# A change to a kernel

A Trainium2 kernel in raw Bass. Each change is traced through the code before it is run; then its result is given, and at the end why.

## The inputs

From the reference program:

~~~python
D_MODEL = 1024
BATCH = 1
SEQ = 1024
DEPTH = 1
MEM_LEN = 256
D_MIX = D_MODEL
GLA_WIDTH = D_MIX // 2
GLA_HEADS = 4
GLA_DV = GLA_WIDTH // GLA_HEADS
GLA_DK = GLA_DV // 2
GLA_KEY_WIDTH = GLA_HEADS * GLA_DK
GATE_RANK = 16
GATE_TAU = 16.0
CHUNK = 64
CONV_WIDTH = D_MIX - GLA_WIDTH
CONV_KERNEL = 31
IN_SIZES = (GLA_KEY_WIDTH, GLA_KEY_WIDTH, GLA_WIDTH, GLA_WIDTH, GATE_RANK, GATE_RANK, 2 * CONV_WIDTH)
IN_WIDTH = sum(IN_SIZES)
XATTN_HEADS = 4
XATTN_DH = D_MODEL // XATTN_HEADS
N_EXPERTS = 32
TOP_K = 4
D_FF_EXPERT = D_MODEL
SWIGLU_ALPHA = 1.702
SWIGLU_LIMIT = 7.0
MOE_BLOCK = 128
RMS_EPS = 1e-6
LN_EPS = 1e-5
kernel_name = "hybrid_gla_conformer_moe_encoder"
_drawn_inputs = setup_inputs
def setup_inputs(seed: int = 0) -> dict:
    key = jax.random.key(seed)
    ks = jax.random.split(key, 32)
    f32 = jnp.float32
    nrm = lambda k, shape, s: jax.random.normal(k, shape, f32) * s
    L = DEPTH
    return {
        "x": nrm(ks[0], (BATCH, SEQ, D_MODEL), 1.0),
        "mem": nrm(ks[1], (BATCH, MEM_LEN, D_MODEL), 1.0),
        "norm_mix_g": 1.0 + nrm(ks[2], (L, D_MODEL), 0.02),
        "w_in": nrm(ks[3], (L, D_MODEL, IN_WIDTH), D_MODEL ** -0.5),
        "gate_w2_fwd": nrm(ks[4], (L, GATE_RANK, GLA_KEY_WIDTH), GATE_RANK ** -0.5),
        "gate_b_fwd": nrm(ks[5], (L, GLA_KEY_WIDTH), 0.1),
        "gate_w2_bwd": nrm(ks[6], (L, GATE_RANK, GLA_KEY_WIDTH), GATE_RANK ** -0.5),
        "gate_b_bwd": nrm(ks[7], (L, GLA_KEY_WIDTH), 0.1),
        "gla_norm_g": 1.0 + nrm(ks[8], (L, GLA_DV), 0.02),
        "conv_w": nrm(ks[9], (L, CONV_KERNEL, CONV_WIDTH), CONV_KERNEL ** -0.5),
        "conv_b": nrm(ks[10], (L, CONV_WIDTH), 0.02),
        "conv_ln_g": 1.0 + nrm(ks[11], (L, CONV_WIDTH), 0.02),
        "conv_ln_b": nrm(ks[12], (L, CONV_WIDTH), 0.02),
        "w_out": nrm(ks[13], (L, D_MIX, D_MODEL), D_MIX ** -0.5),
        "norm_xattn_g": 1.0 + nrm(ks[14], (L, D_MODEL), 0.02),
        "norm_mem_g": 1.0 + nrm(ks[15], (L, D_MODEL), 0.02),
        "xattn_wq": nrm(ks[16], (L, D_MODEL, D_MODEL), D_MODEL ** -0.5),
        "xattn_wk": nrm(ks[17], (L, D_MODEL, D_MODEL), D_MODEL ** -0.5),
        "xattn_wv": nrm(ks[18], (L, D_MODEL, D_MODEL), D_MODEL ** -0.5),
        "xattn_wo": nrm(ks[19], (L, D_MODEL, D_MODEL), D_MODEL ** -0.5),
        "norm_ffn_g": 1.0 + nrm(ks[20], (L, D_MODEL), 0.02),
        "router_w": nrm(ks[21], (L, D_MODEL, N_EXPERTS), D_MODEL ** -0.5),
        "router_b": nrm(ks[22], (L, N_EXPERTS), 0.01),
        "exp_w_up": nrm(ks[23], (L, N_EXPERTS, D_MODEL, 2 * D_FF_EXPERT), D_MODEL ** -0.5),
        "exp_b_up": nrm(ks[24], (L, N_EXPERTS, 2 * D_FF_EXPERT), 0.02),
        "exp_w_down": nrm(ks[25], (L, N_EXPERTS, D_FF_EXPERT, D_MODEL), D_FF_EXPERT ** -0.5),
        "exp_b_down": nrm(ks[26], (L, N_EXPERTS, D_MODEL), 0.02),
        "final_norm_g": 1.0 + nrm(ks[27], (D_MODEL,), 0.02),
    }
def setup_inputs(seed=0):
    import zlib
    import numpy as np
    out = dict(_drawn_inputs(seed))
    spreads = {}
    factors = {'norm_xattn_g': 4.807,
     'norm_mem_g': 3.534,
     'exp_b_up': 5.799,
     'exp_b_down': 17.812,
     'final_norm_g': 9.719,
     'norm_ffn_g': 3.727,
     'router_b': 6.42}
    for name, (base, spread) in spreads.items():
        noise = np.random.default_rng([zlib.crc32(name.encode()), seed]).standard_normal(out[name].shape)
        drawn = base * np.exp(spread * noise) if base else spread * noise
        out[name] = __import__('jax').numpy.asarray(drawn.astype(out[name].dtype))
    for name, factor in factors.items():
        out[name] = (out[name] * factor).astype(out[name].dtype)
    return out
~~~

## The kernel

This version passes the check below. Parts that the changes do not touch are left out, as marked.

~~~python
from contextlib import ExitStack
import concourse.bass as bass
from concourse import mybir
F = mybir.dt.float32
FR = mybir.dt.float32r
BF = mybir.dt.bfloat16
I32 = mybir.dt.int32
U32 = mybir.dt.uint32
U8 = mybir.dt.uint8
ALU = mybir.AluOpType
ACT = mybir.ActivationFunctionType
X = mybir.AxisListType.X
P = 128
S = 1024
D = 1024
KT = D // P
TT = S // P
# ... lines 18 to 28 left out
XDH = D // XH
E = 32
TOPK = 4
FF = 1024
ALPHA, LIMIT = 1.702, 7.0
RMS_EPS, LN_EPS = 1e-6, 1e-5
Q0, K0, V0, R0 = 0, GK, 2 * GK, 2 * GK + GW
# ... lines 36 to 45 stand in the diff
BASE = 16512
def build(nc, A):
    with ExitStack() as ctx:
        def sb(name, shape, dt, kib):
            return nc.alloc_sbuf_tensor_at(name, shape, dt, offset=BASE + int(kib * KIB))
        def sem(name):
            return ctx.enter_context(nc.semaphore(name))
        arena = ctx.enter_context(nc.sbuf_tensor("arena", [P, 212800], U8))
        assert arena is not None
        PS = ctx.enter_context(nc.psum_tensor("PS", [P, 8, 512], F))
# ... lines 56 to 63 left out
        EX = sb("EX", [P, 2, S], F, 48)
# ... lines 65 to 68 left out
        xres = sb("xres", [P, TT, D], F, 64)
# ... lines 70 to 105 left out
        ones = sb("ones", [P, P], F, 197.5)
        before = sb("before", [P, P], F, 198)
        masks = sb("masks", [P, 7, P], U8, 198.5)
        W2 = sb("W2", [2 * RANK, 2, GK], F, 199.5)
        PV = sb("PV", [P, 64], F, 201.5)
        CWT = sb("CWT", [P, TAPS * CT], F, 201.75)
        ngb = sb("ngb", [P, GDV], F, 202.25)
        st8 = sb("st8", [P, 4, 32], F, 202.75)
# ... lines 114 to 119 left out
        pid = sb("pid", [P, 8], F, 205.5)
        iot = sb("iot", [P, P], F, 206)
# ... lines 122 to 127 left out
        IX = sb("IX", [P, TT, 8], U32, 107.25)
        IXf = sb("IXf", [P, TT, 8], F, 107.5)
        gsum = sb("gsum", [P, 2, TT], F, 107.75)
        OH = sb("OH", [P, TT, TOPK, E], F, 108)
        M = sb("M", [P, TT, E], F, 112)
# ... lines 133 to 142 stand in the diff
        di = sb("di", [P, 3, TT * TOPK], I32, 141)
        df = sb("df", [P, 3, TT * TOPK], F, 141.5)
        Mb = sb("Mb", [P, TT, E], BF, 142)
        onesb = sb("onesb", [P, P], BF, 142.5)
        beforeb = sb("beforeb", [P, P], BF, 142.75)
# ... lines 148 to 157 stand in the diff
        pmi = sb("pmi", [P, 2], I32, 200.6875)
        SEL = sb("SEL", [P, P], BF, 200.75)
        vt = sb("vt", [P, 4, NV], F, 201)
        NRAW, NSPL = 4, 4
        raw = sb("raw", [P, NRAW, 4, 512], F, 0)
# ... lines 163 to 168 left out
        xs = sb("xs", [P, 2, D], F, 160)
        glu = sb("glu", [P, 2, 512], F, 168)
        sgm = sb("sgm", [P, 2, 512], F, 172)
# ... lines 172 to 183 stand in the diff
        s_w2z = sem("w2_zeroed")
        s_pvt = sem("vectors_transposed")
# ... lines 186 to 218 left out
        s_rpar, s_ffg, s_h3s = sem("router_loaded"), sem("final_gain_loaded"), sem("h3_stored")
        s_h3e, s_lgp, s_lg, s_top, s_rt = (
            sem(n) for n in ("h3_turned_out", "logit_product", "logits", "top8", "routing_step"))
        s_gx, s_rk, s_rg, s_oh, s_tm, s_gdt, s_gde, s_bd, s_bdr = (
            sem(n) for n in ("gate_exp", "rank_product", "r_gated", "row_onehot", "token_map_product",
                             "gates_turned", "gates_turned_out", "bias_down_product", "bias_down_added"))
        s_bup, s_tab, s_rmi = sem("bias_parts"), sem("tables_ready"), sem("partition_ids")
        s_raw = [sem(f"expert_chunk_loaded{i}") for i in range(NRAW)]
        s_whi, s_wlv, s_wlp, s_wmm = (sem(n) for n in ("chunk_hi", "chunk_lo_by_vector", "chunk_lo_by_pool",
                                                       "chunk_multiplied"))
        s_idx, s_xsl, s_xt, s_xhi, s_xlo = (sem(n) for n in ("index_column", "tokens_gathered", "tokens_turned",
                                                             "tokens_hi", "tokens_lo"))
        s_bsel, s_g, s_upr, s_sg, s_hid, s_ht, s_hhi, s_hlo = (
# ... lines 232 to 240 stand in the diff
        mem_in = A["mem"][0].rearrange("(t p) d -> p t d", p=P)
        out_v = A["out"][0].rearrange("(t p) d -> p t d", p=P)
# ... lines 243 to 262 left out
        GM, ZB, CB, LG_, LB = 0, 8, 12, 16, 20
# ... lines 264 to 270 left out
        def wait_lo(eng, t, c):
            if c % 3 == 0:
                eng.wait_ge(s_wlp, 4 * t + (c - 3) // 3)
            else:
                eng.wait_ge(s_wlv, 8 * t + (c - 3) - (c - 3) // 3)
        def wait_raw(eng, t, c):
            eng.wait_ge(s_raw[chunk_slot(c, NRAW)], 16 * 12 // NRAW * t + 16 * ((c - 4) // NRAW + 1))
# ... lines 278 to 281 left out
        def _(sp):
            sp.dma_start(mem_tm[:], mem_in).then_inc(norms["m"]["loaded"], 16)
            for i in range(4):
                sp.dma_start(xres[:, 2 * i:2 * i + 2, :], x_in[:, 2 * i:2 * i + 2, :]).then_inc(s_xld[i], 16)
            for g, (w, c0) in enumerate(chunks):
                if 2 <= g < N_IN + NR:
                    last = used[min(g, N_IN + 1) - 2]
                    sp.wait_ge(s_mm[last[0]], last[1])
                elif g >= NR:
                    sp.wait_ge(s_mm[used[g - NR][0]], used[g - NR][1])
                sp.dma_start(ring[:, slot_of[g]], w[:, c0:c0 + 256].rearrange("(k p) n -> p k n", p=P)
# ... lines 293 to 299 stand in the diff
                    sp.dma_start(xres[:], x_in).then_inc(s_xre, 16)
            for t in range(TT):
                sp.wait_ge(norms["z"]["scaled"], t + 1)
                sp.dma_start(h3_dram[P * t:P * (t + 1), :], h3[:, t, :]).then_inc(s_h3s, 16)
            def load_chunk(t, c, e_up, e_dn, fresh=False):
                if not fresh:
                    wait_lo(sp, t, c - NRAW)
                if e_dn is None or c < 8:
                    j = c - 4 if e_dn is None and c >= 4 else c
                    w, e, col = w_up, e_up, UPCOL[j // 2]
                else:
                    j = c - 8
                    w, e, col = w_dn, e_dn, 512 * (j // 2)
                src = w[bass.ds(e, 1), 512 * (j % 2):512 * (j % 2 + 1), col:col + 512]
                sp.dma_start(raw[:, chunk_slot(c, NRAW)], src.rearrange("e (k p) n -> p (e k) n", p=P)
                             ).then_inc(s_raw[chunk_slot(c, NRAW)], 16)
            def expert(t):
                return sp.value_load(VT[0:1, 0, bass.ds(t, 1)], min_val=0, max_val=E - 1)
# ... lines 318 to 325 stand in the diff
                with sp.If(t <= used_):
                    eu, ed, en = expert(t), expert(t - 1), expert(t + 1)
                    for c in range(3, 12):
                        load_chunk(t, c, eu, ed)
                    for c in range(3):
                        load_chunk(t + 1, c, en, ed)
            wait_lo(sp, used_ + 1, 1)
# ... lines 333 to 338 stand in the diff
            for i in range(2):
                sp.wait_ge(s_out[i], 16 * TT // 2)
        @block.gpsimd
        def _(pool):
            nc.gpsimd.memset(ones[:], 1.0).then_inc(s_const, 1)
            nc.gpsimd.memset(W2[:], 0.0).then_inc(s_w2z, 1)
            pool.wait_ge(s_const, 1)
            nc.gpsimd.affine_select(out=ident[:], in_=ones[:], compare_op=ALU.is_equal, fill=0.0, base=0,
                                    pattern=[[-1, P]], channel_multiplier=1).then_inc(s_const, 1)
            nc.gpsimd.affine_select(out=before[:], in_=ones[:], compare_op=ALU.is_gt, fill=0.0, base=0,
# ... lines 349 to 355 stand in the diff
            for c in range(CT):
                nc.gpsimd.memset(u_pad[:, c, 0:PAD], 0.0).then_inc(s_pad, 1)
                nc.gpsimd.memset(u_pad[:, c, PAD + S:UW], 0.0).then_inc(s_pad, 1)
            def w_in_lo(c):
                pool.wait_ge(s_dhi, c + 1)
                nc.gpsimd.tensor_tensor(wiL[:, slot_of[c]], ring[:, slot_of[c]], wiH[c % 2][:].bitcast(F),
                                        ALU.subtract).then_inc(s_dlp, 1)
# ... lines 363 to 384 left out
            for i in (1, 0):
                pool.wait_ge(s_yh, 2 - i)
                two = slice(2 * i, 2 * i + 2)
                nc.gpsimd.tensor_tensor(yL[:, two, :], yT[:, two, :], yH[i][:].bitcast(F), ALU.subtract
# ... lines 389 to 392 left out
                w_out_lo(c)
# ... lines 394 to 399 stand in the diff
            def part(ins):
# ... lines 401 to 406 left out
            for rows in (b1, b2):
                part(nc.gpsimd.tensor_tensor(bstage[rows, :], bstage[rows, :], bup[rows, :], ALU.subtract))
            for rows in (b1, b2):
                part(nc.gpsimd.tensor_copy(bup[rows, :], bstage[rows, :]))
            part(nc.gpsimd.tensor_tensor(bstage[b2, :], bstage[b2, :], bup[b2, :], ALU.subtract))
            part(nc.gpsimd.tensor_copy(bup[b2, :], bstage[b2, :]))
# ... lines 413 to 426 stand in the diff
                                        whi[:, chunk_slot(c, NSPL), :].bitcast(F), ALU.subtract
                                        ).then_inc(s_wlp, 1)
# ... lines 429 to 435 stand in the diff
            pool.wait_ge(s_xt, 1)
# ... lines 437 to 439 left out
            pool.wait_ge(s_xt, 2)
# ... lines 441 to 446 stand in the diff
                        lo_by_pool(t, c)
                    pool.wait_ge(s_xt, t + 2)
# ... lines 449 to 464 stand in the diff
            act.dma_start(gmb[:], A["norm_mix_g"][0].partition_broadcast(P)).then_inc(s_gmb, 16)
# ... lines 466 to 473 left out
            def norm_stats(n, src, tiles):
                N = norms[n]
                for t in range(tiles):
# ... lines 477 to 486 left out
                    nc.scalar.activation(sig[:], src[:, t, :], ACT.Square,
                                         accum_out=st8[:, 0, t:t + 1]).then_inc(N["stats_by_scalar"], 1)
                act.wait_ge(N["stats_by_vector"], 1)
                nc.scalar.activation(st8[:, 2, 0:tiles], st8[:, 1, 0:tiles], ACT.Sqrt).then_inc(N["stats_by_scalar"], 1)
# ... lines 491 to 497 left out
            def drain_memory(groups):
                for n in groups:
                    d = drain("mem", n)
                    dst = kx[:, n, :] if n < 8 else vx[:, n % 2, 256 * ((n - 8) // 2):256 * ((n - 8) // 2 + 1)]
                    nc.scalar.copy(dst, PS[:, 4 + n % 4, 0:256]).then_inc(d, 1)
# ... lines 503 to 507 left out
            def split_w_in(c):
# ... lines 509 to 511 left out
                nc.scalar.copy(wiH[c % 2][:], ring[:, slot_of[c]]).then_inc(s_dhi, 1)
# ... lines 513 to 519 left out
            for th in range(2):
# ... lines 521 to 523 left out
                nc.scalar.copy(gT[:, 512 * th:512 * (th + 1)], PS[0:2 * RANK, n % 8, :]).then_inc(d, 1)
# ... lines 525 to 569 left out
            for c in range(CT):
                act.wait_ge(s_lnv, 12 + c)
                act.wait_ge(s_lnp, 4)
                nc.scalar.activation(o_gla[:, 2 * c:2 * c + 2, :], yT[:, c, :].rearrange("p (a b) -> p a b", a=2),
                                     ACT.Identity, bias=PV[:, LB + c:LB + c + 1],
                                     scale=PV[:, LG_ + c:LG_ + c + 1]).then_inc(s_lna, 1)
            for c in range(CT):
                act.wait_ge(s_lna, 6 + c)
                nc.scalar.activation(yT[:, c, :], yT[:, c, :], ACT.Sigmoid, bias=PV[:, LB + c:LB + c + 1],
                                     scale=PV[:, LG_ + c:LG_ + c + 1]).then_inc(s_lna, 1)
# ... lines 580 to 589 left out
            for p in range(2):
# ... lines 591 to 620 left out
                for n in range(16):
# ... lines 622 to 624 left out
                    nc.scalar.activation(sig[:, P * (n % 8):P * (n % 8 + 1)], PS[:, n % 4, 0:P], ACT.Square,
                                         accum_out=st8[:, 0, GH * w + h:GH * w + h + 1]).then_inc(s_osq, 1)
                    nc.scalar.copy(o_gla[:, w, GDV * h:GDV * (h + 1)], PS[:, n % 4, 0:P]).then_inc(s_oe, 1)
            act.wait_ge(s_ov, 1)
            nc.scalar.activation(st8[:, 2, :], st8[:, 1, :], ACT.Sqrt).then_inc(s_oa, 1)
            split_y(0)
            for b in range(2):
                for c in range(CT):
                    n = 2 * c + b
                    act.wait_ge(s_at, CT * b + c + 1)
                    nc.scalar.copy(aH[:, c, 512 * b:512 * (b + 1)], PS[:, n, :]).then_inc(s_ae, 1)
# ... lines 636 to 640 left out
            def split_wq(c):
# ... lines 642 to 646 left out
                nc.scalar.copy(wqH[c % 2][:], ring[:, slot_of[g_q + c]]).then_inc(s_dhi, 1)
# ... lines 648 to 656 left out
            for n in range(16):
                d = drain("q", n)
                nc.scalar.copy(qxT[:, n // 2, 512 * (n % 2):512 * (n % 2 + 1)], bank_groups(n)).then_inc(d, 1)
# ... lines 660 to 667 left out
            def split_wo(c):
# ... lines 669 to 671 left out
                nc.scalar.copy(woH[c % 2][:], ring[:, slot_of[g_o + c]]).then_inc(s_dhi, 1)
            split_wo(0)
            for h in range(XH):
                for t in range(TT):
# ... lines 676 to 679 left out
                    nc.scalar.activation(pr[:, n % 4, :], score_bank(n), ACT.Exp, bias=smx[:, n % 4, 1:2],
                                         scale=XDH ** -0.5, accum_out=smx[:, n % 4, 2:3]).then_inc(s_pe, 1)
# ... lines 682 to 709 left out
            nc.scalar.activation(Gt[:], Gt[:], ACT.Exp).then_inc(s_gx, 1)
            for b in range(2):
                act.wait_ge(s_gdt, b + 1)
                nc.scalar.copy(GDT[:, 512 * b:512 * (b + 1)], PS[0:E, b, :]).then_inc(s_gde, 1)
            def split_hi(t, c, first=False):
                wait_raw(act, t, c)
                if not first:
# ... lines 717 to 723 stand in the diff
                    for i in range(2):
                        ins = nc.scalar.copy(hi[:, b, 4 * i:4 * i + 4, :].rearrange("p k c -> p (k c)"),
# ... lines 726 to 738 left out
            def expert_sigmoid(t, i, both):
                def one(blocks):
                    act.wait_ge(s_g, 2 * t + i + 1)
                    nc.scalar.activation(sgm[:, 0:blocks, :], glu[:, 0:blocks, :], ACT.Sigmoid, scale=ALPHA
# ... lines 743 to 746 left out
                    one(1)
# ... lines 748 to 765 stand in the diff
            nc.scalar.copy(smx[:, 0, 1:2], st8[:, 0, 0:1]).then_inc(s_yev, 1)
            tokens_hi(0)
            both0 = two_blocks(0)
            for c in range(4, 9):
                split_hi(0, c, first=c < 4 + NSPL)
# ... lines 771 to 779 left out
            with act.Fori(1, NVIS + 1) as t:
                with act.If(t <= used_):
# ... lines 782 to 796 left out
                    split_hi(t + 1, 1)
# ... lines 798 to 811 stand in the diff
            nc.vector.tensor_tensor(xor[:], xor[:], mtmp[:].bitcast(I32), ALU.bitwise_xor).then_inc(s_mask, 1)
            for l, s in enumerate(LEVELS):
                dve.wait_ge(s_mask, 2 * l + 1)
                nc.vector.tensor_scalar(mtmp[:], xor[:], float(2 * s), None, ALU.is_lt).then_inc(s_mask, 1)
# ... lines 816 to 822 left out
            def norm_scale(n, src, tiles, g, dst):
                N = norms[n]
                dve.wait_ge(N["stats_by_scalar"], tiles)
                nc.vector.tensor_scalar(st8[:, 1, 0:tiles], st8[:, 0, 0:tiles], 1.0 / D, RMS_EPS,
                                        ALU.mult, ALU.add).then_inc(N["stats_by_vector"], 1)
                dve.wait_ge(N["stats_by_scalar"], tiles + 1)
                nc.vector.reciprocal(st8[:, 3, 0:tiles], st8[:, 2, 0:tiles]).then_inc(N["stats_by_vector"], 1)
# ... lines 830 to 847 left out
            def split_norm(n, gain, gain_loaded, low_part):
# ... lines 849 to 853 left out
                nc.vector.reciprocal(st8[:, 3, 0:TT], st8[:, 2, 0:TT]).then_inc(N["stats_by_vector"], 1)
# ... lines 855 to 919 left out
            for p in range(2):
# ... lines 921 to 933 left out
                for d, dst in ((0, Bf), (1, Rb)):
                    for w in range(TT):
                        nc.vector.tensor_tensor_scan(out=dst[:, P * w:P * (w + 1)], data0=ones[:],
                                                     data1=EX[:, d, P * w:P * (w + 1)], initial=0.0,
# ... lines 938 to 1067 left out
            def wo_lo(c):
                dve.wait_ge(s_dhi, N_IN + 8 + c + 1)
                nc.vector.tensor_tensor(woL[c % 2][:], ring[:, slot_of[len(chunks) - 4 + c]], woH[c % 2][:].bitcast(F),
                                        ALU.subtract).then_inc(s_dlv, 1)
            def xout_lo(h):
                for b in range(4):
                    dve.wait_ge(s_ax, 4 * h + b + 1)
                    k, cols = 2 * h + b // 2, slice(512 * (b % 2), 512 * (b % 2 + 1))
                    nc.vector.tensor_tensor(oxL[:, k, cols], PS[:, 4 + b, :], oxH[:, k, cols].bitcast(F),
                                            ALU.subtract).then_inc(s_axl, 1)
            wo_lo(0)
            def normalise(n):
                m = smx[:, n % 4, :]
                dve.wait_ge(s_pe, n + 1)
                nc.vector.reciprocal(m[:, 3:4], m[:, 2:3]).then_inc(s_sv, 1)
# ... lines 1083 to 1085 left out
            for h in range(XH):
                for t in range(TT):
# ... lines 1088 to 1092 left out
                    nc.vector.reduce_max(m[:, 0:1], score_bank(n), X).then_inc(s_sv, 1)
# ... lines 1094 to 1109 left out
            nc.vector.reciprocal(st8[:, 3, 0:TT], st8[:, 2, 0:TT]).then_inc(N["stats_by_vector"], 1)
            dve.wait_ge(N["stats_by_vector"], 2)
            dve.wait_ge(s_rpar, 3 * 16)
            def logits(t):
                dve.wait_ge(s_lgp, t + 1)
                nc.vector.tensor_tensor(LG[:, t, :], PS[:, 4 + t % 2, 0:E], rbb[:], ALU.add).then_inc(s_lg, 1)
# ... lines 1116 to 1130 left out
            def step(ins):
                nonlocal rt
                rt += 1
                ins.then_inc(s_rt, 1)
                dve.wait_ge(s_rt, rt)
# ... lines 1136 to 1150 left out
            tA = tmpA[:, 0:TT * TOPK * E].rearrange("p (t k e) -> p t k e", t=TT, k=TOPK)
            for k in range(TOPK):
                step(nc.vector.tensor_tensor(tA[:, :, k, :], OH[:, :, k, :],
                                             Gt[:, :, k:k + 1].broadcast_to([P, TT, E]), ALU.mult))
# ... lines 1155 to 1196 stand in the diff
            tB = tmpA[:, 0:NV * E].rearrange("p (v e) -> p v e", e=E)
# ... lines 1198 to 1224 stand in the diff
            for t in range(TT):
                for b in range(2):
                    n = 2 * t + b
                    dve.wait_ge(s_bd, n + 1)
                    xh = xres[:, t, 512 * b:512 * (b + 1)]
                    nc.vector.tensor_tensor(xh, xh, PS[:, n % 4, :], ALU.add).then_inc(s_bdr, 1)
            dve.wait_ge(s_bdr, 2 * TT)
            def lo_by_vector(t, c):
                dve.wait_ge(s_whi, 12 * t + c - 3)
                nc.vector.tensor_tensor(wlo[:, chunk_slot(c, NSPL), :], raw[:, chunk_slot(c, NRAW), :],
# ... lines 1235 to 1241 stand in the diff
                for b in range(blocks):
                    for i in range(2):
                        ins = nc.vector.tensor_tensor(flat(lo, b, i), PS[:, 4 + 2 * b + i, :],
                                                      flat(hi, b, i).bitcast(F), ALU.subtract)
# ... lines 1246 to 1291 left out
            used_ = dve.value_load(usedb[0:1, 0:1], min_val=1, max_val=NVIS)
# ... lines 1293 to 1310 left out
            with dve.Fori(1, NVIS + 1) as t:
                with dve.If(t <= used_):
# ... lines 1313 to 1325 left out
                    tokens_lo(t + 1)
                    lo_by_vector(t + 1, 1)
# ... lines 1328 to 1357 stand in the diff
            pe.wait_ge(s_const, 2)
            pe.wait_ge(s_par, 10 * 16)
# ... lines 1360 to 1605 left out
            for t in range(TT):
# ... lines 1607 to 1614 left out
                if t:
# ... lines 1616 to 1622 stand in the diff
                for j in range(t):
# ... lines 1624 to 1634 left out
            def down_bias(i):
                if i >= 4:
                    pe.wait_ge(s_bdr, i - 3)
# ... lines 1638 to 1642 left out
            for i in range(4):
# ... lines 1644 to 1652 stand in the diff
                down_bias(i)
# ... lines 1654 to 1660 stand in the diff
                        ins = pe.transpose(PS[:, 4 + 2 * b + k // 4, P * (k % 4):P * (k % 4 + 1)],
                                           src[:, b, P * k:P * (k + 1)], ident[:])
# ... lines 1663 to 1686 left out
            def up(t, both, c0):
                def all_groups(blocks):
                    for i in range(4):
                        if i < 2:
                            if c0 == 0:
                                pe.wait_ge(s_yev, 2 * t - 1 + i)
# ... lines 1693 to 1722 left out
            used_ = pe.value_load(usedb[0:1, 0:1], min_val=1, max_val=NVIS)
# ... lines 1724 to 1756 left out
~~~

## The check

Each version is built for the chip and then run in the instruction-level simulator with its race detector on. The run must end, and the outputs must be finite and agree with the reference within bounds. A version can fail by a data race, a semaphore race, a deadlock, NaN or inf, wrong values, a read of memory that it has not written, or a refusal by the build. The simulator fills memory that was never written with NaN and refuses most reads of bytes that still belong to an earlier tile.

## Change 1, to the kernel above

~~~diff
--- before.py
+++ after.py
@@ -36,10 +36,9 @@
 G0 = R0 + GW
 A0 = G0 + 2 * RANK
 B0 = A0 + CW_
-NBLK = (S * TOPK + E * (P - 1) + P - 1) // P
-NB = 66
 NVIS = (S * TOPK + E * (2 * P - 1)) // (2 * P)
 NV = NVIS + 3
+NB = 2 * NV
 RT_M, RT_GD = 9, 17
 LEVELS = [64, 32, 16, 8, 4, 2, 1]
 KIB = 1024
@@ -133,10 +132,10 @@
         slot0 = sb("slot0", [P, TT, E], F, 113)
         ex1 = sb("ex1", [P, 8, E], F, 114)
         exi = sb("exi", [P, 2, E], I32, 115)
-        tmpA = sb("tmpA", [P, NB * E], F, 116)
+        tmpA = sb("tmpA", [P, NV * E], F, 116)
         tmpC = sb("tmpC", [P, NV * E], F, 168)
         rowhot = sb("rowhot", [P, 2, TOPK, P], F, 125)
-        blkhot = sb("blkhot", [P, TT * TOPK, NB], F, 175)
+        blkhot = sb("blkhot", [P, 2, TOPK, 2, NB], F, 175)
         GD = sb("GD", [P, TT, E], F, 132)
         GDT = sb("GDT", [E, S], F, 133)
         bdn = sb("bdn", [E, D], F, 137)
@@ -148,10 +147,13 @@
         gfb = sb("gfb", [P, D], F, 189)
         bstage = sb("bstage", [P, 2 * FF], F, 152)
         Gt = sb("Gt", [P, TT, TOPK], F, 198.5)
-        rowof = sb("rowof", [P, TT * TOPK], U32, 198.75)
-        TM = sb("TM", [P, NB], U32, 199)
+        row_gate = sb("row_gate", [P, NB], F, 204.5)
+        TS = sb("TS", [P, NB], U32, 205)
+        TG = sb("TG", [P, NB], U32, 203.5)
+        pad_rows = sb("pad_rows", [P, NB], F, 204)
+        idxs = sb("idxs", [P, 2], U32, 198.75)
         EB = sb("EB", [P, NV], F, 199.375)
-        VT = sb("VT", [P, 3, NV], I32, 199.625)
+        VT = sb("VT", [P, 2, NV], I32, 199.625)
         usedb = sb("usedb", [P, 1], I32, 200.5)
         idxc = sb("idxc", [P, 2], U32, 200.5625)
         pmod = sb("pmod", [P, 2], F, 200.625)
@@ -172,12 +174,11 @@
         hid = sb("hid", [P, 2, FF], F, 176)
         bup = sb("bup", [P, 2 * FF], BF, 184)
         yb = sb("yb", [P, 2, D], F, 189)
-        yg = sb("yg", [P, 8, D], F, 0)
         fo = sb("fo", [P, 2, D], F, 32)
         fgb = sb("fgb", [P, D], F, 40)
         sqs = sb("sqs", [P, D], F, 44)
         h3_dram = nc.dram_tensor("h3_scratch", (S, D), F, kind="Internal").ap()
-        ys_dram = nc.dram_tensor("ys_scratch", ((NBLK + 1) * P, D), F, kind="Internal").ap()
+        acc_dram = nc.dram_tensor("acc_scratch", (S + 2 * P, D), F, kind="Internal").ap()
         s_par = sem("params_loaded")
         s_const = sem("constants_built")
         s_mask = sem("masks_built")
@@ -232,9 +233,10 @@
             sem(n) for n in ("bias_selector", "glu_clamped", "up_banks_read", "expert_sigmoid", "hidden",
                              "hidden_turned", "hidden_hi", "hidden_lo"))
         s_yev, s_yst = sem("rows_drained"), sem("rows_stored")
-        s_yg = [sem(f"rows_gathered{i}") for i in range(8)]
-        s_ac, s_fa, s_fv, s_fo = (sem(n) for n in ("row_added", "final_by_scalar", "final_by_vector",
-                                                   "final_scaled"))
+        s_acc, s_six, s_ybz = sem("residual_stored"), sem("scatter_index_column"), sem("rows_zeroed")
+        s_sum = [sem(f"sum_loaded{i}") for i in range(4)]
+        s_fa, s_fv, s_fr, s_fi, s_fo = (sem(n) for n in ("final_squares", "final_means", "final_roots", "final_inverses",
+                                                          "final_scaled"))
         w_in, w_out = A["w_in"][0], A["w_out"][0]
         wq, wk, wv, wo = (A[f"xattn_w{c}"][0] for c in "qkvo")
         x_in = A["x"][0].rearrange("(t p) d -> p t d", p=P)
@@ -293,7 +295,7 @@
                              ).then_inc(s_ring[slot_of[g]], 16)
                 if g == 18 + NR:
                     sp.wait_ge(s_const, 1)
-                    fresh_rows = ys_dram[S * TOPK:(NBLK + 1) * P, :].rearrange("(p b) (r c) -> p (b r) c", p=P, c=P)
+                    fresh_rows = acc_dram[S:S + 2 * P, :].rearrange("(p b) (r c) -> p (b r) c", p=P, c=P)
                     sp.dma_start(fresh_rows, ones[:].unsqueeze(1).broadcast_to(
                         [P, fresh_rows.shape[1], P])).then_inc(s_xre, 16)
                     sp.wait_ge(s_oe, 2 * 16)
@@ -318,8 +320,13 @@
             sp.wait_ge(s_tab, 1)
             used_ = sp.value_load(usedb[0:1, 0:1], min_val=1, max_val=NVIS)
             e0, e1 = expert(0), expert(1)
-            for c in range(4, 12):
-                load_chunk(0, c, e0, None, fresh=c < 4 + NRAW)
+            for c in range(4, 4 + NRAW):
+                load_chunk(0, c, e0, None, fresh=True)
+            for t in range(TT):
+                sp.wait_ge(s_bdr, 2 * (t + 1))
+                sp.dma_start(acc_dram[P * t:P * (t + 1), :], xres[:, t, :]).then_inc(s_acc, 16)
+            for c in range(4 + NRAW, 12):
+                load_chunk(0, c, e0, None)
             for c in range(3):
                 load_chunk(1, c, e1, None)
             with sp.Fori(1, NVIS + 1) as t:
@@ -333,6 +340,10 @@
             wait_lo(sp, used_ + 1, 2)
             wait_lo(sp, used_ + 1, 0)
             sp.dma_start(fgb[:], A["final_norm_g"].partition_broadcast(P)).then_inc(s_ffg, 16)
+            sp.wait_ge(s_yst, 32 * used_ + 32)
+            sums = acc_dram[0:S, :].rearrange("(t p) d -> p t d", p=P)
+            for i in range(4):
+                sp.dma_start(xres[:, 2 * i:2 * i + 2, :], sums[:, 2 * i:2 * i + 2, :]).then_inc(s_sum[i], 16)
             for t in range(TT):
                 sp.wait_ge(s_fo, t + 1)
                 sp.dma_start(out_v[:, t, :], fo[:, t % 2, :]).then_inc(s_out[t % 2], 16)
@@ -349,7 +360,7 @@
                                     pattern=[[1, P]], channel_multiplier=-1).then_inc(s_const, 1)
             nc.gpsimd.iota(xor[:], pattern=[[1, P]], base=0, channel_multiplier=0).then_inc(s_const, 1)
             nc.gpsimd.iota(mtmp[:].bitcast(I32), pattern=[[0, P]], base=0, channel_multiplier=1).then_inc(s_const, 1)
-            nc.gpsimd.iota(pid[:], pattern=[[P, 8]], base=0, channel_multiplier=1,
+            nc.gpsimd.iota(pid[:], pattern=[[P, 8]], base=1, channel_multiplier=1,
                            allow_small_or_imprecise_dtypes=True).then_inc(s_const, 1)
             nc.gpsimd.iota(iot[:], pattern=[[1, P]], base=0, channel_multiplier=0,
                            allow_small_or_imprecise_dtypes=True).then_inc(s_const, 1)
@@ -394,6 +405,8 @@
             pool.wait_ge(s_mm["o"], 32)
             nc.gpsimd.memset(onesb[:], 1.0).then_inc(s_rmi, 1)
             nc.gpsimd.tensor_copy(beforeb[:], before[:]).then_inc(s_rmi, 1)
+            nc.gpsimd.iota(pad_rows[:], pattern=[[0, NV], [P, 2]], base=S + 1, channel_multiplier=1,
+                           allow_small_or_imprecise_dtypes=True).then_inc(s_rmi, 1)
             pool.wait_ge(s_bld, 4 * 16)
             b0, b1, b2 = (slice(E * i, E * (i + 1)) for i in range(3))
             bp = 0
@@ -413,14 +426,26 @@
             pool.wait_ge(s_rt, 1)
             nc.gpsimd.iota(pmi[:], pattern=[[0, 2]], base=0, channel_multiplier=1).then_inc(s_rmi, 1)
             def index_columns(t):
-                b0 = pool.value_load(VT[0:1, 1, bass.ds(t, 1)], min_val=0, max_val=NBLK - 1)
-                nc.gpsimd.tensor_copy(idxc[:], TM[:, bass.ds(b0, 2)]).then_inc(s_idx, 1)
+                pool.wait_ge(s_tab, 1)
+                nc.gpsimd.tensor_copy(idxc[:], TG[:, bass.ds(2 * t, 2)]).then_inc(s_idx, 1)
                 pool.wait_ge(s_idx, t + 1)
             def gather():
                 for b in range(2):
                     nc.gpsimd.indirect_dma_start(xs[:, b, :], None, h3_dram,
                                                  bass.IndirectOffsetOnAxis(ap=idxc[:, b:b + 1], axis=0)
                                                  ).then_inc(s_xsl, 16)
+            def scatter(t, first=False):
+                if not first:
+                    pool.wait_ge(s_yev, 2 * t + 4)
+                    pool.wait_ge(s_yst, 32 * t + 32)
+                pool.wait_ge(s_tab, 1)
+                nc.gpsimd.tensor_copy(idxs[:], TS[:, bass.ds(2 * t, 2)]).then_inc(s_six, 1)
+                pool.wait_ge(s_acc, 16 * TT)
+                pool.wait_ge(s_six, 1 if first else t + 2)
+                nc.gpsimd.tensor_tensor(vt[:, 3, 0:1], pmod[:, 0:1], pmod[:, 1:2], ALU.subtract)
+                for b in range(2):
+                    nc.gpsimd.indirect_dma_start(acc_dram, bass.IndirectOffsetOnAxis(ap=idxs[:, b:b + 1], axis=0),
+                                                 yb[:, b, :], None, compute_op=ALU.add).then_inc(s_yst, 16)
             def lo_by_pool(t, c):
                 pool.wait_ge(s_whi, 12 * t + c - 3)
                 nc.gpsimd.tensor_tensor(wlo[:, chunk_slot(c, NSPL), :], raw[:, chunk_slot(c, NRAW), :],
@@ -429,7 +454,7 @@
             pool.wait_ge(s_tab, 1)
             pool.wait_ge(s_h3s, 16 * TT)
             used_ = pool.value_load(usedb[0:1, 0:1], min_val=1, max_val=NVIS)
-            nc.gpsimd.memset(yb[:], 0.0).then_inc(s_yst, 1)
+            nc.gpsimd.memset(yb[:], 0.0).then_inc(s_ybz, 1)
             index_columns(0)
             gather()
             lo_by_pool(0, 6)
@@ -441,6 +466,8 @@
             index_columns(2)
             lo_by_pool(1, 0)
             gather()
+            pool.wait_ge(s_ybz, 1)
+            scatter(NV - 1, first=True)
             with pool.Fori(1, NVIS + 1) as t:
                 with pool.If(t <= used_):
                     for c in (3, 6, 9):
@@ -449,16 +476,7 @@
                     index_columns(t + 2)
                     lo_by_pool(t + 1, 0)
                     gather()
-            pool.wait_ge(s_yst, 16 * used_ + 1)
-            wait_lo(pool, used_ + 1, 0)
-            wait_lo(pool, used_ + 1, 2)
-            nc.gpsimd.tensor_tensor(pmod[:, 0:1], pmod[:, 0:1], pmod[:, 1:2], ALU.mult)
-            for i in range(TT * TOPK):
-                if i >= 8:
-                    pool.wait_ge(s_ac, i - 7)
-                nc.gpsimd.indirect_dma_start(yg[:, i % 8, :], None, ys_dram[0:NBLK * P, :],
-                                             bass.IndirectOffsetOnAxis(ap=rowof[:, i:i + 1], axis=0)
-                                             ).then_inc(s_yg[i % 8], 16)
+                    scatter(t - 1)
         @block.scalar
         def _(act):
             act.wait_ge(s_w2z, 1)
@@ -717,7 +735,7 @@
                     wait_multiplied(act, t, c - NSPL)
                 nc.scalar.copy(whi[:, chunk_slot(c, NSPL), :], raw[:, chunk_slot(c, NRAW), :]).then_inc(s_whi, 1)
             def two_blocks(t):
-                return act.value_load(VT[0:1, 2, bass.ds(t, 1)], min_val=0, max_val=1)
+                return act.value_load(VT[0:1, 1, bass.ds(t, 1)], min_val=0, max_val=1)
             def turned_hi(turned, t, hi, blocks, done):
                 act.wait_ge(turned, t + 1)
                 for b in range(blocks):
@@ -748,18 +766,15 @@
             def drain_rows(t, i, both):
                 def one(blocks):
                     wait_multiplied(act, t, 9 + 2 * i)
-                    act.wait_ge(s_yst, 16 * t - 15)
+                    act.wait_ge(s_yst, 32 * t)
                     for b in range(blocks):
-                        ins = nc.scalar.copy(yb[:, b, 512 * i:512 * (i + 1)], PS[:, 2 * i + b, :])
+                        ins = nc.scalar.activation(yb[:, b, 512 * i:512 * (i + 1)], PS[:, 2 * i + b, :], ACT.Identity,
+                                                   scale=row_gate[:, bass.ds(2 * t - 2 + b, 1)])
                     ins.then_inc(s_yev, 1)
                 with act.If(both >= 1):
                     one(2)
                 with act.Else():
                     one(1)
-            def store_rows(t):
-                b0 = act.value_load(VT[0:1, 1, bass.ds(t, 1)], min_val=0, max_val=NBLK - 1)
-                act.dma_start(ys_dram[bass.ds(b0 * P, 2 * P), :].rearrange("(b p) d -> p b d", p=P), yb[:]
-                              ).then_inc(s_yst, 16)
             act.wait_ge(s_tab, 1)
             used_ = act.value_load(usedb[0:1, 0:1], min_val=1, max_val=NVIS)
             nc.scalar.copy(smx[:, 0, 0:1], st8[:, 0, 0:1]).then_inc(s_yev, 1)
@@ -798,14 +813,18 @@
                     drain_rows(t, 1, both_last)
                     hidden_hi(t, both)
                     split_hi(t + 1, 2)
-                    act.wait_ge(s_yev, 2 * t + 2)
-                    store_rows(t - 1)
+            def root_by_scalar(t):
+                act.wait_ge(s_fv, t + 1)
+                nc.scalar.activation(st8[:, 2, t:t + 1], st8[:, 1, t:t + 1], ACT.Sqrt).then_inc(s_fr, 1)
             for t in range(TT):
-                act.wait_ge(s_ac, TOPK * (t + 1))
+                act.wait_ge(s_sum[t // 2], 16)
+                if t:
+                    act.wait_ge(s_fa, t)
                 nc.scalar.activation(sqs[:], xres[:, t, :], ACT.Square, accum_out=st8[:, 0, t:t + 1]
                                      ).then_inc(s_fa, 1)
-                act.wait_ge(s_fv, 2 * t + 1)
-                nc.scalar.activation(st8[:, 2, t:t + 1], st8[:, 1, t:t + 1], ACT.Sqrt).then_inc(s_fa, 1)
+                if t:
+                    root_by_scalar(t - 1)
+            root_by_scalar(TT - 1)
         @block.vector
         def _(dve):
             dve.wait_ge(s_const, 5)
@@ -1155,42 +1174,33 @@
             step(nc.vector.tensor_reduce(GD[:], tA.rearrange("p t k e -> p t e k"), X, ALU.add))
             assert rt == RT_GD
             dve.wait_ge(s_rk, 2)
-            nblk, pend, pstb, pst, nvis, vend, vst, first = (ex1[:, i, :] for i in range(8))
-            step(nc.vector.tensor_scalar(exi[:, 0, :], PS[:, 7, 0:E], float(P - 1), None, ALU.add))
-            step(nc.vector.tensor_scalar(exi[:, 1, :], exi[:, 0, :], 7, None, ALU.arith_shift_right))
-            step(nc.vector.tensor_copy(nblk, exi[:, 1, :]))
-            step(nc.vector.tensor_tensor_scan(out=pend, data0=ones[:, 0:E], data1=nblk, initial=0.0,
-                                              op0=ALU.mult, op1=ALU.add))
-            step(nc.vector.tensor_tensor(pstb, pend, nblk, ALU.subtract))
-            step(nc.vector.tensor_scalar(pst, pstb, float(P), None, ALU.mult))
-            step(nc.vector.tensor_scalar(exi[:, 0, :], exi[:, 1, :], 1.0, None, ALU.add))
-            step(nc.vector.tensor_scalar(exi[:, 1, :], exi[:, 0, :], 1, None, ALU.arith_shift_right))
+            pst, nvis, vend, vst, rows_end = (ex1[:, i, :] for i in range(5))
+            step(nc.vector.tensor_scalar(exi[:, 0, :], PS[:, 7, 0:E], float(2 * P - 1), None, ALU.add))
+            step(nc.vector.tensor_scalar(exi[:, 1, :], exi[:, 0, :], 8, None, ALU.arith_shift_right))
             step(nc.vector.tensor_copy(nvis, exi[:, 1, :]))
             step(nc.vector.tensor_tensor_scan(out=vend, data0=ones[:, 0:E], data1=nvis, initial=0.0,
                                               op0=ALU.mult, op1=ALU.add))
             step(nc.vector.tensor_tensor(vst, vend, nvis, ALU.subtract))
-            step(nc.vector.scalar_tensor_tensor(out=first, in0=vst, scalar=-2.0, in1=pstb, op0=ALU.mult,
-                                                op1=ALU.add))
+            step(nc.vector.tensor_scalar(pst, vst, float(2 * P), None, ALU.mult))
+            step(nc.vector.tensor_tensor(rows_end, PS[:, 7, 0:E], pst, ALU.add))
             step(nc.vector.tensor_tensor(slot0[:], PS[:, 6, 0:TT * E].rearrange("p (t e) -> p t e", e=E),
                                          pst.unsqueeze(1).broadcast_to([P, TT, E]), ALU.add))
             for k in range(TOPK):
                 step(nc.vector.tensor_tensor(tA[:, :, k, :], OH[:, :, k, :], slot0[:], ALU.mult))
             step(nc.vector.tensor_reduce(df[:, 0, :], tA.rearrange("p t k e -> p (t k) e"), X, ALU.add))
-            step(nc.vector.tensor_copy(rowof[:], df[:, 0, :]))
             step(nc.vector.tensor_copy(di[:, 0, :], df[:, 0, :]))
             step(nc.vector.tensor_scalar(di[:, 1, :], di[:, 0, :], 7, None, ALU.arith_shift_right))
             step(nc.vector.tensor_scalar(di[:, 2, :], di[:, 0, :], P - 1, None, ALU.bitwise_and))
             step(nc.vector.tensor_copy(df[:, 1:3, :], di[:, 1:3, :]))
-            step(nc.vector.tensor_tensor(blkhot[:], iot[:, 0:NB].unsqueeze(1).broadcast_to([P, TT * TOPK, NB]),
-                                         df[:, 1, :].unsqueeze(2).broadcast_to([P, TT * TOPK, NB]), ALU.is_equal))
-            nc.vector.tensor_tensor(blkhot[:].rearrange("p (t k) b -> p t (k b)", t=TT),
-                                    blkhot[:].rearrange("p (t k) b -> p t (k b)", t=TT),
-                                    pid[:].unsqueeze(2).broadcast_to([P, TT, TOPK * NB]), ALU.mult
-                                    ).then_inc(s_oh, 1)
             for t in range(TT):
                 ks = slice(TOPK * t, TOPK * (t + 1))
                 if t >= 2:
                     dve.wait_ge(s_tm, t - 1)
+                ids, gates = blkhot[:, t % 2, :, 0, :], blkhot[:, t % 2, :, 1, :]
+                step(nc.vector.tensor_tensor(ids, iot[:, 0:NB].unsqueeze(1).broadcast_to([P, TOPK, NB]),
+                                             df[:, 1, ks].unsqueeze(2).broadcast_to([P, TOPK, NB]), ALU.is_equal))
+                step(nc.vector.tensor_tensor(gates, ids, Gt[:, t, :].unsqueeze(2).broadcast_to([P, TOPK, NB]), ALU.mult))
+                nc.vector.tensor_scalar(ids, ids, pid[:, t:t + 1], None, ALU.mult).then_inc(s_oh, 1)
                 nc.vector.tensor_tensor(rowhot[:, t % 2], iot[:].unsqueeze(1).broadcast_to([P, TOPK, P]),
                                         df[:, 2, ks].unsqueeze(2).broadcast_to([P, TOPK, P]),
                                         ALU.is_equal).then_inc(s_oh, 1)
@@ -1198,27 +1208,30 @@
             visit = iot[:, 0:NV]
             over_v = lambda ap: ap.unsqueeze(1).broadcast_to([P, NV, E])
             over_e = lambda ap: ap.unsqueeze(2).broadcast_to([P, NV, E])
-            ve, vb, vp, v2 = (vt[:, i, :] for i in range(4))
+            ve, vb, v2 = (vt[:, i, :] for i in range(3))
             step(nc.vector.tensor_tensor(tB, over_v(vend), over_e(visit), ALU.is_le))
             step(nc.vector.tensor_reduce(ve, tB, X, ALU.add))
             step(nc.vector.tensor_scalar(ve, ve, float(E - 1), None, ALU.min))
             tC = tmpC[:, 0:NV * E].rearrange("p (v e) -> p v e", e=E)
             step(nc.vector.tensor_tensor(tC, over_v(iot[:, 0:E]), over_e(ve), ALU.is_equal))
-            for src, dst_ in ((first, vb), (pend, vp)):
-                step(nc.vector.tensor_tensor(tB, tC, over_v(src), ALU.mult))
-                step(nc.vector.tensor_reduce(dst_, tB, X, ALU.add))
-            step(nc.vector.scalar_tensor_tensor(out=vb, in0=visit, scalar=2.0, in1=vb, op0=ALU.mult, op1=ALU.add))
-            step(nc.vector.scalar_tensor_tensor(out=v2, in0=vb, scalar=1.0, in1=vp, op0=ALU.add, op1=ALU.is_lt))
-            step(nc.vector.tensor_scalar(vb, vb, float(NBLK - 1), None, ALU.min))
-            step(nc.vector.tensor_copy(VT[:, 0:2, :], vt[:, 0:2, :]))
-            step(nc.vector.tensor_copy(VT[:, 2, :], v2))
+            step(nc.vector.tensor_tensor(tB, tC, over_v(rows_end), ALU.mult))
+            step(nc.vector.tensor_reduce(vb, tB, X, ALU.add))
+            step(nc.vector.scalar_tensor_tensor(out=vb, in0=visit, scalar=-2.0 * P, in1=vb, op0=ALU.mult, op1=ALU.add))
+            step(nc.vector.tensor_scalar(v2, vb, float(P), None, ALU.is_gt))
+            step(nc.vector.tensor_copy(VT[:, 0, :], ve))
+            step(nc.vector.tensor_copy(VT[:, 1, :], v2))
             step(nc.vector.tensor_copy(usedb[:], vend[:, E - 1:E]))
-            dve.wait_ge(s_rmi, 3)
+            dve.wait_ge(s_rmi, 4)
             step(nc.vector.tensor_scalar(pmi[:, 0:1], pmi[:, 0:1], E - 1, None, ALU.bitwise_and))
             step(nc.vector.tensor_copy(pmod[:, 0:1], pmi[:, 0:1]))
             step(nc.vector.tensor_scalar(EB[:], ve, pmod[:, 0:1], None, ALU.is_equal))
             dve.wait_ge(s_tm, TT)
-            step(nc.vector.tensor_copy(TM[:], PS[:, 4, 0:NB]))
+            step(nc.vector.scalar_tensor_tensor(out=pad_rows[:], in0=PS[:, 4, 0:NB], scalar=0.0, in1=pad_rows[:],
+                                                op0=ALU.is_equal, op1=ALU.mult))
+            step(nc.vector.scalar_tensor_tensor(out=TS[:], in0=PS[:, 4, 0:NB], scalar=-1.0, in1=pad_rows[:],
+                                                op0=ALU.add, op1=ALU.add))
+            step(nc.vector.tensor_scalar(TG[:], TS[:], float(S - 1), None, ALU.min))
+            step(nc.vector.tensor_copy(row_gate[:], PS[:, 4, NB:2 * NB]))
             def bias_selector(t):
                 nc.vector.tensor_scalar(SEL[:], ones[:], EB[:, bass.ds(t, 1)], None, ALU.mult).then_inc(s_bsel, 1)
             nc.vector.tensor_copy(pmod[:, 1:2], pmod[:, 0:1]).then_inc(s_tab, 1)
@@ -1235,7 +1248,7 @@
                                         whi[:, chunk_slot(c, NSPL), :].bitcast(F), ALU.subtract
                                         ).then_inc(s_wlv, 1)
             def two_blocks(t):
-                return dve.value_load(VT[0:1, 2, bass.ds(t, 1)], min_val=0, max_val=1)
+                return dve.value_load(VT[0:1, 1, bass.ds(t, 1)], min_val=0, max_val=1)
             def turned_lo(t, split, hi, lo, blocks, done):
                 dve.wait_ge(split, t + 1)
                 flat = lambda ap, b, i: ap[:, b, 4 * i:4 * i + 4, :].rearrange("p k c -> p (k c)")
@@ -1328,30 +1341,20 @@
                     hidden_lo(t, both)
                     lo_by_vector(t + 1, 2)
             def final(t):
-                dve.wait_ge(s_fv, 2 * t + 2)
+                dve.wait_ge(s_fr, t + 1)
+                nc.vector.reciprocal(st8[:, 3, t:t + 1], st8[:, 2, t:t + 1]).then_inc(s_fi, 1)
+                dve.wait_ge(s_fi, t + 1)
                 if t >= 2:
                     dve.wait_ge(s_out[t % 2], 16 * (t // 2))
                 nc.vector.scalar_tensor_tensor(out=fo[:, t % 2, :], in0=xres[:, t, :], scalar=st8[:, 3, t:t + 1],
                                                in1=fgb[:], op0=ALU.mult, op1=ALU.mult).then_inc(s_fo, 1)
-            def root(t):
-                dve.wait_ge(s_fa, 2 * t + 1)
+            dve.wait_ge(s_ffg, 16)
+            for t in range(TT):
+                dve.wait_ge(s_fa, t + 1)
                 nc.vector.tensor_scalar(st8[:, 1, t:t + 1], st8[:, 0, t:t + 1], 1.0 / D, RMS_EPS, ALU.mult,
                                         ALU.add).then_inc(s_fv, 1)
-                dve.wait_ge(s_fa, 2 * t + 2)
-                nc.vector.reciprocal(st8[:, 3, t:t + 1], st8[:, 2, t:t + 1]).then_inc(s_fv, 1)
-            dve.wait_ge(s_ffg, 16)
-            for t in range(TT):
-                for k in range(TOPK):
-                    i = TOPK * t + k
-                    dve.wait_ge(s_yg[i % 8], 16 * (i // 8 + 1))
-                    if k:
-                        dve.wait_ge(s_ac, i)
-                    nc.vector.scalar_tensor_tensor(out=xres[:, t, :], in0=yg[:, i % 8, :], scalar=Gt[:, t, k:k + 1],
-                                                   in1=xres[:, t, :], op0=ALU.mult, op1=ALU.add).then_inc(s_ac, 1)
                 if t:
-                    root(t - 1)
                     final(t - 1)
-            root(TT - 1)
             final(TT - 1)
         @block.tensor
         def _(pe):
@@ -1616,7 +1619,7 @@
                     router(t - 1)
             router(TT - 1)
             pe.wait_ge(s_rt, RT_M)
-            pe.wait_ge(s_rmi, 2)
+            pe.wait_ge(s_rmi, 3)
             for t in range(TT):
                 o = PS[:, 6, E * t:E * (t + 1)]
                 ins = pe.matmul(o, beforeb[:], Mb[:, t, :], start=True, stop=(t == 0))
@@ -1644,9 +1647,10 @@
                 down_bias(i)
             pe.wait_ge(s_lg, TT)
             for t in range(TT):
-                pe.wait_ge(s_oh, t + 2)
+                pe.wait_ge(s_oh, 2 * t + 2)
                 for k in range(TOPK):
-                    ins = pe.matmul(PS[:, 4, 0:NB], rowhot[:, t % 2, k, :], blkhot[:, TOPK * t + k, :],
+                    ins = pe.matmul(PS[:, 4, 0:2 * NB], rowhot[:, t % 2, k, :],
+                                    blkhot[:, t % 2, k].rearrange("p a b -> p (a b)"),
                                     start=(t == 0 and k == 0), stop=(t == TT - 1 and k == TOPK - 1))
                 ins.then_inc(s_tm, 1)
             for i in range(4, 2 * TT):
@@ -1654,7 +1658,7 @@
             pe.wait_ge(s_tab, 1)
             pe.wait_ge(s_bup, 8)
             def two_blocks(t):
-                return pe.value_load(VT[0:1, 2, bass.ds(t, 1)], min_val=0, max_val=1)
+                return pe.value_load(VT[0:1, 1, bass.ds(t, 1)], min_val=0, max_val=1)
             def turn(src, blocks, done):
                 for b in range(blocks):
                     for k in range(KT):
~~~

### Trace

1. The diff in order.
 - Constants: NBLK goes, NV=50 stays, NB becomes 100.
 - Layout: tmpA and blkhot change shape; rowof and TM go; row_gate, TS, TG, pad_rows and idxs arrive; VT has 2 rows.
 - DRAM: ys_dram becomes acc_dram (1280 x 1024); in SBUF, yg goes.
 - Semaphores: s_yg and s_ac out; s_acc, s_six, s_ybz, s_sum, s_fr, s_fi in.
 - SP: ones fill, residual store, reload of sums into xres.
 - Pool: pid base 1, pad_rows iota, index_columns, accumulating scatter, final gathers removed.
 - Scalar: gated drain_rows, store_rows removed, new final loop.
 - Vector: tables, blkhot per t, new final loop.
 - PE: waits on s_rmi and s_oh, matmul width 2*NB in bank 4.

2. Sizes. NVIS = (4096+32*255)//256 = 47, so NV=50 and NB=100. tmpA is 6400 B from 116, ending at 122.25; the largest views, 1024 and 1600 floats, fit. blkhot is 2*4*2*100*4 = 6400 B from 175, ending at 181.25, less than before. tmpC ends at 174.25. VT is 400 B from 199.625 and ends before usedb at 200.5. TG spans 203.5 to 203.89, pad_rows 204 to 204.39, row_gate 204.5 to 204.89, TS 205 to 205.39; st8 ends at 203.25 and pid starts at 205.5. The tensors declared in lines 114 to 119 are left out, so an overlap there cannot be judged. Nine semaphores leave (8+1) and nine come (3+4+2).

3. Do slots, blocks and visits agree? nvis = (count+255)>>8, and pst = 256*vst. A slot's block is slot>>7 = 2*visit+b, under 94. `TG[:, bass.ds(2 * t, 2)]` reads that pair; t reaches used_+2 = 49, columns 98 and 99, inside 100. Rows left in a visit are count+256*vst-256*visit, and `is_gt` P decides two blocks. For count 200: 200 > 128, two blocks; for 100, one. Consistent.

4. Token table. PE accumulates 2*NB = 200 columns in bank 4, under 512. Each (row, block) gets at most one nonzero term. pid now starts at 1, so an empty slot reads 0 and token n reads n+1. pad_rows becomes S+1+p+128b where empty, else 0; TS = value-1+pad gives n, or 1024+p+128b, at most 1279 of 1280 rows. TG clamps to 1023. `in0=PS` is the single PSUM input of each Vector op. Only one tensor input comes from PSUM, which the PSUM page permits. Every result goes through step() before s_tab.

5. Is blkhot reused too early? At t=2 the code waits s_tm>=1, the matmuls of t=0; at t=7, s_tm>=6, those of t=5. ids is a step, gates is a step reading ids, and only then is ids multiplied in place with s_oh +1; rowhot adds 1. PE waits 2t+2: 2 at t=0, 16 at t=7, matching totals. Gt was already used for GD, so it is written.

6. s_rmi: memset 1, copy 2, pad_rows 3, pmi 4. PE waits 3, Vector waits 4 before touching pad_rows and pmi. The pmi iota follows only s_rt>=1, long before PE's other wait. No circle.

7. Scatter uniqueness. The DMA page warns that repeated indices in one accumulating scatter lose addends. One DMA covers 128 slots of one expert: its tokens are distinct, and its pads are distinct by p. Blocks 0 and 1 of a visit hold different tokens of the same expert, with pads 1024..1151 and 1152..1279. So the two in flight touch disjoint rows. Different experts can share a token, hence the need for a wait between visits.

8. s_yst and s_yev by hand. First scatter: visit 49, all pads, yb zero after s_ybz; s_yst = 32, s_six = 1. Loop t=1: Scalar drains after s_yst>=32, s_yev goes 2 to 4; scatter(0) waits 4 and 32, s_six>=2, then s_yst = 64. At t=10: drain waits 320, scatter(9) waits s_yev 22 and s_yst 320, s_six>=11, leaves 352. At the last, 32*used_+32, which SP awaits. The two DMAs share the semaphore, but only the full sum is awaited. No later scatter starts before it, so the shared-count warning does not bite. idxs is rewritten only after that wait as well.

9. The accumulate destination. Does every row exist first? Rows 0..1023 come from xres after s_bdr>=2(t+1), and Pool waits s_acc>=128. Pad rows get ones under s_xre. The reload of xres, whose s_xre wait is in left-out lines, is queued on SP after it. The lines shown do not print that wait; the residual adds need that reload. A full 32 would include the fill.

10. Single-block visits: `one(1)` leaves yb[:,1] with older finite rows, sent to pad rows only. Gate scale `row_gate[:, bass.ds(2 * t - 2 + b, 1)]` at t=1 is columns 0 and 1, the visit t-1 being drained. This is a legal [P,1] scale for ScalarE. Pad gates are 0.

11. Deadlock question: can Pool stuck in scatter(t-1) stall the drain it awaits? Pool does lo_by_pool(t+1,0) and the gather first. Scalar's drain at t needs s_yst>=32t, posted by the scatter of trip t-1. Before the loop, SP queues four chunk loads, then the residual stores on s_bdr, which Vector and PE supply with no expert chunk. Closed.

12. The removed Pool block held waits `wait_lo` 0 and 2 before the final phase. sqs sits at 44 to 48. Scalar now waits s_sum, issued by SP after wait_lo 1, 2, 0 and after s_yst. The last scatter follows the last drain, which follows PE's chunk 11. fo is guarded by s_ffg, issued after the same wait_lo lines. The xres reload follows all scatters, and those followed s_acc.

13. Final loop. Scalar: square 0 (s_fa 1), square 1 (s_fa 2) then root 0 on s_fv>=1. Vector: mean 0, s_fa>=2, mean 1, final(0) on s_fr>=1, s_fi>=1, then fo. Last: root 7 on s_fv>=8, final(7) on s_fr>=8. sqs rewrites wait s_fa>=t. Each s_sum has one DMA. SP's s_out waits remain 64 each.

14. The unguarded Pool write to `vt[:, 3, 0:1]` recurs each trip, on the same partitions of each core. Waits on s_idx and s_six for later Pool ops stand between repeats, and v2 now uses row 2. pmod is complete at s_tab.

15. Weighing: no certain fault found. The riskiest new access is the read-modify-write of acc_dram, closed by `pool.wait_ge(s_yst, 32 * t + 32)` between visits and by disjoint rows within one. Residual risk is the hidden layout near 204 and how the detector treats two indirect writes in flight. A pass is forecast.

Verdict before the run: it passes the check (chance of passing: 77 in 100).

### Result

The version passed the check. It also gave the right result on a Trainium2 chip.

## Why change 1 passed

A near version produced NaN or inf:

~~~text
NonfiniteError: pmod_159 has 4 nonfinite elements, 3.125%
~~~

From that version to this one:

~~~diff
--- before.py
+++ after.py
@@ -443,5 +443,5 @@
                 pool.wait_ge(s_acc, 16 * TT)
                 pool.wait_ge(s_six, 1 if first else t + 2)
-                nc.gpsimd.tensor_tensor(pmod[:, 0:1], pmod[:, 0:1], pmod[:, 1:2], ALU.mult)
+                nc.gpsimd.tensor_tensor(vt[:, 3, 0:1], pmod[:, 0:1], pmod[:, 1:2], ALU.subtract)
                 for b in range(2):
                     nc.gpsimd.indirect_dma_start(acc_dram, bass.IndirectOffsetOnAxis(ap=idxs[:, b:b + 1], axis=0),
~~~

The easiest place to break is a side computation whose result no printed line uses. `scatter` runs once before the loop and again on each executed trip through `scatter(t - 1)`.

The near version wrote `pmod[:, 0:1]` back as its product with `pmod[:, 1:2]`, which the Vector engine had set to the same value. By the code, partition p holds p & 31, so after n scatters it holds that value to the power n+1.

For 31, 31^25 is about 1.9e37 and 31^26 about 6e38, above the fp32 maximum of about 3.4e38. 30^26, about 2.5e38, still fits. The 25th multiplication, likely in trip t=24, therefore overflows exactly partitions 31, 63, 95 and 127. That is 4 of 128, the message's "4 nonfinite elements, 3.125%".

The passing line puts `ALU.subtract` of two unchanged equal columns into `vt[:, 3, 0:1]`. The result is 0 every time, with no feedback. Row 3 is free, since `ve, vb, v2` take rows 0 to 2.

The deciding rule is the check's demand for finite values, applied to the recurrence in the code. The real sums are kept apart by `pool.wait_ge(s_yst, 32 * t + 32)` and by distinct rows within a visit, as the Trainium skill's DMA page requires of accumulates.

The trace in hindsight. The forecast was right. Steps 7 and 8 carry it: rows within a visit are disjoint, and the full count separates visits; their numbers recount correctly.

Step 14 reached the line that the near version broke but tested only ordering. It never asked what value a repeated update could reach, nor said that the result is always 0.

Step 6 is false in "The pmi iota follows only s_rt>=1": `pool.wait_ge(s_bld, 4 * 16)` and the bias-part work also precede it on Pool. The order it needs still holds.

Step 9 rested on a left-out `s_xre` wait, and step 2 on left-out tensors near 204. The pass settles the layout and the detector doubt in the simulator, and the separate chip run gave the right result.

To carry over. When a change moves an instruction from run-once code into a repeated body, check whether its output feeds its own input, and run the value to the last trip, even where no output depends on it.
